# Down-projection weight sums: two of the four Winograd block sums moved from the vector engine to accumulating DMAs on the GpSimd queue, with new load order, semaphores and waits

A Trainium2 kernel in raw Bass, reviewed for correctness before it was run.

## The reference

~~~python
import math
import jax, jax.numpy as jnp
from jax import lax
import numpy as np
D_MODEL = 2048
BATCH = 1
SEQ = 512
DEPTH = 1
N_MIXERS = 2
NSA_HEADS = 16
NSA_GROUPS = 4
NSA_HEAD_DIM = 128
NSA_REP = NSA_HEADS // NSA_GROUPS
CMP_LEN = 32
CMP_STRIDE = 16
SEL_BLOCK = 64
N_SELECT = 16
WINDOW = 512
Q_BLOCK = 128
NSA_IN = NSA_HEADS * NSA_HEAD_DIM + 6 * NSA_GROUPS * NSA_HEAD_DIM + 3 * NSA_HEADS
ML_HEADS = 8
ML_V_DIM = D_MODEL // ML_HEADS
ML_QK_DIM = ML_V_DIM // 2
ML_CHUNK = 64
ML_IN = 2 * ML_HEADS * ML_QK_DIM + 2 * ML_HEADS * ML_V_DIM + 2 * ML_HEADS
D_FF = -(-8 * D_MODEL // (3 * 256)) * 256
EPS = 1e-6
NEG_INIT = -1e30
kernel_name = 'hybrid_nsa_mlstm_swiglu_trunk'
def rms_norm(x, g):
    x32 = x.astype(jnp.float32)
    y = x32 * lax.rsqrt(jnp.mean(x32 * x32, axis=-1, keepdims=True) + EPS)
    return (y * g.astype(jnp.float32)).astype(x.dtype)
def masked_softmax(s, mask):
    s = jnp.where(mask, s.astype(jnp.float32), -jnp.inf)
    m = jnp.max(s, axis=-1, keepdims=True)
    m = jnp.where(jnp.isfinite(m), m, 0.0)
    p = jnp.exp(s - m)
    return p / jnp.maximum(jnp.sum(p, axis=-1, keepdims=True), 1e-30)
def compress_kv(kv, pos, w1, b1, w2):
    B, S, G, dh = kv.shape
    n_cmp = (S - CMP_LEN) // CMP_STRIDE + 1
    idx = jnp.arange(n_cmp)[:, None] * CMP_STRIDE + jnp.arange(CMP_LEN)[None, :]
    blocks = kv[:, idx] + pos[None, None, :, None, :]
    blocks = jnp.transpose(blocks, (0, 1, 3, 2, 4)).reshape(B, n_cmp, G, CMP_LEN * dh)
    hdn = jax.nn.gelu(blocks @ w1 + b1)
    return hdn @ w2
def nsa_mixer(h, w_in, b_gate, q_g, k_g, cmp_pos, cmp_w1, cmp_b1, cmp_w2, w_out):
    B, S, _ = h.shape
    G, R, dh = NSA_GROUPS, NSA_REP, NSA_HEAD_DIM
    qd, kvd = NSA_HEADS * dh, G * dh
    proj = h @ w_in
    q = rms_norm(proj[..., :qd].reshape(B, S, G, R, dh), q_g)
    kv = proj[..., qd:qd + 6 * kvd].reshape(B, S, 6, G, dh)
    gates = jax.nn.sigmoid(proj[..., qd + 6 * kvd:] + b_gate).reshape(B, S, G, R, 3)
    k_cmp = rms_norm(compress_kv(kv[:, :, 0], cmp_pos[0], cmp_w1[0], cmp_b1[0], cmp_w2[0]), k_g[0])
    v_cmp = compress_kv(kv[:, :, 1], cmp_pos[1], cmp_w1[1], cmp_b1[1], cmp_w2[1])
    k_sel = rms_norm(kv[:, :, 2], k_g[1])
    v_sel = kv[:, :, 3]
    k_win = rms_norm(kv[:, :, 4], k_g[2])
    v_win = kv[:, :, 5]
    n_cmp = k_cmp.shape[1]
    n_sel = S // SEL_BLOCK
    k_top = min(N_SELECT, n_sel)
    cmp_start = jnp.arange(n_cmp) * CMP_STRIDE
    cmp_end = cmp_start + CMP_LEN - 1
    sel_start = jnp.arange(n_sel) * SEL_BLOCK
    overlap = ((cmp_start[:, None] < sel_start[None, :] + SEL_BLOCK)
               & (cmp_start[:, None] + CMP_LEN > sel_start[None, :])).astype(jnp.float32)
    ks_blk = jnp.transpose(k_sel.reshape(B, n_sel, SEL_BLOCK, G, dh), (0, 3, 1, 2, 4))
    vs_blk = jnp.transpose(v_sel.reshape(B, n_sel, SEL_BLOCK, G, dh), (0, 3, 1, 2, 4))
    kw_pad = jnp.pad(k_win, ((0, 0), (WINDOW, 0), (0, 0), (0, 0)))
    vw_pad = jnp.pad(v_win, ((0, 0), (WINDOW, 0), (0, 0), (0, 0)))
    scale = dh ** -0.5
    bi = jnp.arange(B)[:, None, None, None]
    gi = jnp.arange(G)[None, :, None, None]
    jj = jnp.arange(n_sel)
    def block(qb):
        s0 = qb * Q_BLOCK
        t = s0 + jnp.arange(Q_BLOCK)
        qx = lax.dynamic_slice_in_dim(q, s0, Q_BLOCK, axis=1)
        gx = lax.dynamic_slice_in_dim(gates, s0, Q_BLOCK, axis=1)
        s = jnp.einsum('bqgrd,bcgd->bgrqc', qx, k_cmp) * scale
        p_cmp = masked_softmax(s, cmp_end[None, :] <= t[:, None])
        o_cmp = jnp.einsum('bgrqc,bcgd->bqgrd', p_cmp.astype(v_cmp.dtype), v_cmp)
        imp = jnp.einsum('bgrqc,cj->bgqj', p_cmp, overlap)
        cur = t // SEL_BLOCK
        valid = jj[None, :] <= cur[:, None]
        forced = (jj[None, :] == 0) | (jj[None, :] == cur[:, None]) | (jj[None, :] == cur[:, None] - 1)
        score = jnp.where(valid, jnp.where(forced, jnp.inf, imp), -jnp.inf)
        top_val, top_idx = lax.top_k(score, k_top)
        blk_ok = top_val > -jnp.inf
        kg = ks_blk[bi, gi, top_idx]
        vg = vs_blk[bi, gi, top_idx]
        s = jnp.einsum('bqgrd,bgqknd->bgrqkn', qx, kg) * scale
        key_pos = top_idx[..., None] * SEL_BLOCK + jnp.arange(SEL_BLOCK)
        smask = blk_ok[..., None] & (key_pos <= t[None, None, :, None, None])
        nk = k_top * SEL_BLOCK
        p = masked_softmax(s.reshape(B, G, R, Q_BLOCK, nk), smask.reshape(B, G, 1, Q_BLOCK, nk))
        o_sel = jnp.einsum('bgrqm,bgqmd->bqgrd', p.astype(vg.dtype), vg.reshape(B, G, Q_BLOCK, nk, dh))
        kw = lax.dynamic_slice_in_dim(kw_pad, s0, WINDOW + Q_BLOCK, axis=1)
        vw = lax.dynamic_slice_in_dim(vw_pad, s0, WINDOW + Q_BLOCK, axis=1)
        pos = s0 - WINDOW + jnp.arange(WINDOW + Q_BLOCK)
        wmask = (pos[None, :] >= 0) & (pos[None, :] <= t[:, None]) & (t[:, None] - pos[None, :] < WINDOW)
        s = jnp.einsum('bqgrd,bkgd->bgrqk', qx, kw) * scale
        p = masked_softmax(s, wmask)
        o_win = jnp.einsum('bgrqk,bkgd->bqgrd', p.astype(vw.dtype), vw)
        return gx[..., 0:1] * o_cmp + gx[..., 1:2] * o_sel + gx[..., 2:3] * o_win
    out = lax.map(block, jnp.arange(S // Q_BLOCK))
    out = jnp.moveaxis(out, 0, 1).reshape(B, S, NSA_HEADS * dh)
    return out @ w_out
def mlstm_mixer(h, w_in, b_if, out_g, w_out):
    B, S, _ = h.shape
    H, dk, dv, L = ML_HEADS, ML_QK_DIM, ML_V_DIM, ML_CHUNK
    nc = S // L
    proj = (h @ w_in).astype(jnp.float32)
    cuts = [H * dk, 2 * H * dk, 2 * H * dk + H * dv, 2 * H * dk + 2 * H * dv, 2 * H * dk + 2 * H * dv + H]
    q, k, v, o, ig, fg = jnp.split(proj, cuts, axis=-1)
    b_if = b_if.astype(jnp.float32)
    ig = ig + b_if[:H]
    lf = jax.nn.log_sigmoid(fg + b_if[H:])
    def chunks(a, d):
        return jnp.transpose(a.reshape(B, nc, L, H, d), (1, 0, 3, 2, 4))
    qc = chunks(q, dk)
    kc = chunks(k * dk ** -0.5, dk)
    vc = chunks(v, dv)
    igc = jnp.transpose(ig.reshape(B, nc, L, H), (1, 0, 3, 2))
    lfc = jnp.transpose(lf.reshape(B, nc, L, H), (1, 0, 3, 2))
    tril = jnp.tril(jnp.ones((L, L), dtype=bool))
    def step(carry, xs):
        C, n, m = carry
        qx, kx, vx, ix, fx = xs
        b = jnp.cumsum(fx, axis=-1)
        D = jnp.where(tril, b[..., :, None] - b[..., None, :] + ix[..., None, :], -jnp.inf)
        m_inter = b + m[..., None]
        m_t = jnp.maximum(m_inter, jnp.max(D, axis=-1))
        A = jnp.exp(D - m_t[..., None]) * jnp.einsum('bhtd,bhsd->bhts', qx, kx)
        dec = jnp.exp(m_inter - m_t)
        num = jnp.einsum('bhts,bhsv->bhtv', A, vx) + dec[..., None] * jnp.einsum('bhtd,bhdv->bhtv', qx, C)
        den = jnp.sum(A, axis=-1) + dec * jnp.einsum('bhtd,bhd->bht', qx, n)
        hx = num / jnp.maximum(jnp.abs(den), jnp.exp(-m_t))[..., None]
        b_last = b[..., -1]
        g = b_last[..., None] - b + ix
        m_new = jnp.maximum(b_last + m, jnp.max(g, axis=-1))
        w = jnp.exp(g - m_new[..., None])
        cd = jnp.exp(b_last + m - m_new)
        C = cd[..., None, None] * C + jnp.einsum('bhs,bhsd,bhsv->bhdv', w, kx, vx)
        n = cd[..., None] * n + jnp.einsum('bhs,bhsd->bhd', w, kx)
        return (C, n, m_new), hx
    init = (jnp.zeros((B, H, dk, dv), jnp.float32), jnp.zeros((B, H, dk), jnp.float32),
            jnp.full((B, H), NEG_INIT, jnp.float32))
    _, hs = lax.scan(step, init, (qc, kc, vc, igc, lfc))
    hs = jnp.transpose(hs, (1, 0, 3, 2, 4)).reshape(B, S, H, dv)
    hs = rms_norm(hs, out_g.reshape(H, dv)).reshape(B, S, H * dv)
    y = jax.nn.sigmoid(o) * hs
    return y.astype(h.dtype) @ w_out
def swiglu(h, wg, wu, wd):
    return (jax.nn.silu(h @ wg) * (h @ wu)) @ wd
def setup_inputs(seed: int = 0) -> dict:
    key = jax.random.key(seed)
    ks = jax.random.split(key, 24)
    n_nsa = sum(1 for i in range(DEPTH) if i % N_MIXERS == 0)
    n_ml = sum(1 for i in range(DEPTH) if i % N_MIXERS == 1)
    dh = NSA_HEAD_DIM
    f32 = jnp.float32
    def nrm(k, shape, scale):
        return jax.random.normal(k, shape, f32) * scale
    f_bias = jnp.linspace(3.0, 6.0, ML_HEADS, dtype=f32)
    b_if = jnp.concatenate([nrm(ks[14], (n_ml, ML_HEADS), 0.1),
                            f_bias[None, :] + nrm(ks[15], (n_ml, ML_HEADS), 0.1)], axis=-1)
    return {
        'x': nrm(ks[0], (BATCH, SEQ, D_MODEL), 1.0),
        'norm_mix_g': 1.0 + nrm(ks[1], (DEPTH, D_MODEL), 0.02),
        'norm_ffn_g': 1.0 + nrm(ks[2], (DEPTH, D_MODEL), 0.02),
        'nsa_w_in': nrm(ks[3], (n_nsa, D_MODEL, NSA_IN), D_MODEL ** -0.5),
        'nsa_b_gate': nrm(ks[4], (n_nsa, 3 * NSA_HEADS), 0.1),
        'nsa_q_norm_g': 1.0 + nrm(ks[5], (n_nsa, dh), 0.02),
        'nsa_k_norm_g': 1.0 + nrm(ks[6], (n_nsa, 3, dh), 0.02),
        'nsa_cmp_pos': nrm(ks[7], (n_nsa, 2, CMP_LEN, dh), 0.1),
        'nsa_cmp_w1': nrm(ks[8], (n_nsa, 2, CMP_LEN * dh, dh), (CMP_LEN * dh) ** -0.5),
        'nsa_cmp_b1': nrm(ks[9], (n_nsa, 2, dh), 0.02),
        'nsa_cmp_w2': nrm(ks[10], (n_nsa, 2, dh, dh), dh ** -0.5),
        'nsa_w_out': nrm(ks[11], (n_nsa, NSA_HEADS * dh, D_MODEL), (NSA_HEADS * dh) ** -0.5),
        'ml_w_in': nrm(ks[12], (n_ml, D_MODEL, ML_IN), D_MODEL ** -0.5),
        'ml_b_if': b_if,
        'ml_out_norm_g': 1.0 + nrm(ks[13], (n_ml, ML_HEADS * ML_V_DIM), 0.02),
        'ml_w_out': nrm(ks[16], (n_ml, ML_HEADS * ML_V_DIM, D_MODEL), (ML_HEADS * ML_V_DIM) ** -0.5),
        'ffn_w_gate': nrm(ks[17], (DEPTH, D_MODEL, D_FF), D_MODEL ** -0.5),
        'ffn_w_up': nrm(ks[18], (DEPTH, D_MODEL, D_FF), D_MODEL ** -0.5),
        'ffn_w_down': nrm(ks[19], (DEPTH, D_FF, D_MODEL), D_FF ** -0.5),
    }
def reference(x, norm_mix_g, norm_ffn_g, nsa_w_in, nsa_b_gate, nsa_q_norm_g, nsa_k_norm_g,
              nsa_cmp_pos, nsa_cmp_w1, nsa_cmp_b1, nsa_cmp_w2, nsa_w_out,
              ml_w_in, ml_b_if, ml_out_norm_g, ml_w_out,
              ffn_w_gate, ffn_w_up, ffn_w_down):
    for i in range(DEPTH):
        j = i // N_MIXERS
        h = rms_norm(x, norm_mix_g[i])
        if i % N_MIXERS == 0:
            x = x + nsa_mixer(h, nsa_w_in[j], nsa_b_gate[j], nsa_q_norm_g[j], nsa_k_norm_g[j],
                              nsa_cmp_pos[j], nsa_cmp_w1[j], nsa_cmp_b1[j], nsa_cmp_w2[j], nsa_w_out[j])
        else:
            x = x + mlstm_mixer(h, ml_w_in[j], ml_b_if[j], ml_out_norm_g[j], ml_w_out[j])
        h = rms_norm(x, norm_ffn_g[i])
        x = x + swiglu(h, ffn_w_gate[i], ffn_w_up[i], ffn_w_down[i])
    return x
_drawn_inputs = setup_inputs
def setup_inputs(seed=0):
    import zlib
    import numpy as np
    out = dict(_drawn_inputs(seed))
    spreads = {}
    factors = {'norm_mix_g': 8.0,
     'norm_ffn_g': 3.832,
     'nsa_b_gate': 7.011,
     'nsa_q_norm_g': 8.0,
     'nsa_k_norm_g': 8.0,
     'nsa_cmp_b1': 8.0}
    for name, (base, spread) in spreads.items():
        noise = np.random.default_rng([zlib.crc32(name.encode()), seed]).standard_normal(out[name].shape)
        drawn = base * np.exp(spread * noise) if base else spread * noise
        out[name] = __import__('jax').numpy.asarray(drawn.astype(out[name].dtype))
    for name, factor in factors.items():
        out[name] = (out[name] * factor).astype(out[name].dtype)
    return out
~~~

## The kernel before

This version passed the check below.

Parts that the change does not touch are left out, as marked.

~~~python
import concourse.bass as bass
from concourse import mybir
from contextlib import ExitStack
P = 128
S, D = 512, 2048
HEADS, GROUPS, DH = 16, 4, 128
REP = HEADS // GROUPS
CMP_LEN, CMP_STRIDE = 32, 16
N_CMP = (S - CMP_LEN) // CMP_STRIDE + 1
CPAD = 32
SEL_BLOCK, N_SELECT, WINDOW = 64, 16, 512
D_FF = 5632
EPS = 1e-6
MASKED = -2.0 ** 100
FLOOR = -2.0 ** 66
TT = S // P
KD = D // P
QCOL = 0
KVCOL = [HEADS * DH + n * GROUPS * DH for n in range(6)]
GATECOL = HEADS * DH + 6 * GROUPS * DH
NG = 3 * HEADS
UNIT = 1024
RAW, RING = 2, 4
CMP_UNITS = 13
P0, P_UNITS = 2 * CMP_UNITS, 16
A0 = P0 + GROUPS * P_UNITS
B0 = A0 + 24
F0 = B0 + 8
SLABS = D_FF // 512
G_UNITS, QUAD, DOWN = 16, 7, 14
TURN = G_UNITS + DOWN
UPS = [("g", j) for j in range(G_UNITS)]
MIXED = [("g", 0), ("g", 1), ("d", 0), ("d", 1)] \
    + [e for r in range(6) for e in (("g", 2 + r), ("d", 2 + 2 * r), ("d", 3 + 2 * r))] + UPS[8:]
DOWNS = [("d", j) for j in range(DOWN)]
PAIRS = (SLABS - 3) // 2
T3_DONE, T1_DONE, T2_DONE, T4_DONE = 1, 2, 3, 4
S1, S2, S3, N4, M0A, M1A, M1B = range(7)
LEFT = [M0A, M1A, S2, S1, S3, N4, M1B]
LAST = GROUPS - 1
OWN = LAST * REP
STEPS = REP * 2 * TT
HEAD_FILL = [0, 1, 2, 3]
FILL_P = [[4, 5, 6], [7], [], [8], [9], [], [10], [11], [12], [13], [14], [15], [], [], [16], [17],
          [18], [19], [20], [21], [22, 23], [], [24], [25], [26], [], [27], [28], [], [], [29], [30]]
TAIL_P = [31]
FILL_A = [[4, 5], []] + [[h + 6 * c for h in half] for c in range(6) for half in ([6, 7], [8, 9], [10, 11], [])] \
    + [[42], [43], [], [], [44], [45]]
TAIL_A, END_A = [46], 47
V_AT, K_AT, Q_AT = (next(i for i, f in enumerate(FILL_P) if u in f) for u in (7, 15, 23))
KSUM_AT, KB_AT, KB2_AT, QSUM_AT, KSPLIT_AT = 13, 17, 19, 26, STEPS - 2
assert S // SEL_BLOCK <= N_SELECT and WINDOW >= S
assert sum(FILL_P, HEAD_FILL) + TAIL_P == list(range(2 * P_UNITS)) and len(FILL_P) == STEPS
assert sum(FILL_A, HEAD_FILL) + TAIL_A + [END_A] == list(range(48)) and len(FILL_A) == STEPS
def nsa_swiglu_block(nc, x, mix_g, ffn_g, w_in, b_gate, q_g, k_g, cmp_pos, cmp_w1, cmp_b1, cmp_w2,
                     w_out, w_gate, w_up, w_down, out):
    f32, f32r, bf16 = mybir.dt.float32, mybir.dt.float32r, mybir.dt.bfloat16
    ACT, ALU, AX = mybir.ActivationFunctionType, mybir.AluOpType, mybir.AxisListType
    NC4 = N_CMP * GROUPS
    ctx = ExitStack()
    with ctx:
        def sb(name, shape, dt=f32):
            return ctx.enter_context(nc.sbuf_tensor(name, shape, dt))
        def over(name, shape, at, dt=f32):
            return nc.alloc_sbuf_tensor_at(name, shape, dt, offset=at)
        def sem(name):
            return ctx.enter_context(nc.semaphore(name))
# ... lines 68 to 77 left out
        CB = [P, CMP_STRIDE, S // CMP_STRIDE + 2, GROUPS]
# ... lines 79 to 81 left out
        opsh, opsl = over("opsh", [P, 2, QUAD, 256], q_at, f32r), over("opsl", [P, 2, QUAD, 256], q_at + 14 * 1024, f32r)
        t3 = over("t3", [P, UNIT], q_at + 28 * 1024)
        down = over("down", [P, 4, UNIT], q_at + 40 * 1024)
        stage_at = nc.sbuf_base
        kst, vst = sb("kst", [P, 2, S]), sb("vst", [P, 2, S])
# ... lines 87 to 89 left out
        PT_AT = [0, 3, 6, 4]
# ... lines 91 to 121 left out
        ps = ctx.enter_context(nc.psum_tensor("ps", [P, 8, S], f32))
# ... lines 123 to 137 left out
        c_hi, c_lo, hb_ready, gelu_done = sem("c_hi"), sem("c_lo"), sem("hb_ready"), sem("gelu_done")
        kc_done, kc_sq, kc_raw, kcsum_done, kc_den = (sem(n) for n in ("kc_done", "kc_sq", "kc_raw", "kcsum_done", "kc_den"))
        kc_root, kc_diag, kcb_done, kc_norm = sem("kc_root"), sem("kc_diag"), sem("kcb_done"), sem("kc_norm")
        kc_hi, kc_lo, vc_done, vc_hi, vc_ready = (sem(n) for n in ("kc_hi", "kc_lo", "vc_done", "vc_hi", "vc_ready"))
        vst_ready, ksq_ready, kst_ready, ksum_done = sem("vst_ready"), sem("ksq_ready"), sem("kst_ready"), sem("ksum_done")
        k_den, k_root, kdiag_ready, kb_done, k_norm = (sem(n) for n in ("k_den", "k_root", "kdiag_ready", "kb_done", "k_norm"))
        q_hi, q_lo, qsq_ready, qsum_done = sem("q_hi"), sem("q_lo"), sem("qsq_ready"), sem("qsum_done")
        q_den, rqn_ready, k_hi, k_lo, v_hi, v_lo = (sem(n) for n in ("q_den", "rqn_ready", "k_hi", "k_lo", "v_hi", "v_lo"))
        group_ready, cs_done, cs_ready, c_exp, pc_ready = (sem(n) for n in ("group_ready", "cs_done", "cs_ready", "c_exp", "pc_ready"))
        trc_done, ptc_hi, ptc_ready = sem("trc_done"), sem("ptc_hi"), sem("ptc_ready")
        s_done, nb_ready, exp_done, p_ready = sem("s_done"), sem("nb_ready"), sem("exp_done"), sem("p_ready")
        tr_done, pt_hi, pt_lo, pv_done, o_ready = (sem(n) for n in ("tr_done", "pt_hi", "pt_lo", "pv_done", "o_ready"))
        ot_hi, ot_lo, own_hi, own_lo = sem("ot_hi"), sem("ot_lo"), sem("own_hi"), sem("own_lo")
        x2a_added, x2b_added, x2_sq = sem("x2a_added"), sem("x2b_added"), sem("x2_sq")
        h2_ready, h2T_banks, h2T_hi, h2T_lo = sem("h2_ready"), sem("h2T_banks"), sem("h2T_hi"), sem("h2T_lo")
        r2_den, r2_root, r2_diag, rb_done = sem("r2_den"), sem("r2_root"), sem("r2_diag"), sem("rb_done")
        gs_ready, silu_done, m_ready, m_hi, m_lo = (sem(n) for n in ("gs_ready", "silu_done", "m_ready", "m_hi", "m_lo"))
        down_loaded = [sem(f"down_loaded{i}") for i in range(4)]
        sums_ready, m_sums = sem("sums_ready"), sem("m_sums")
        y_added, stored = sem("y_added"), sem("stored")
        w_in_v = w_in[0].rearrange("(q k p) c -> q p k c", k=4, p=P)
        w_in_8 = w_in[0].rearrange("(q k p) c -> q p k c", k=8, p=P)
        w_gate_v = w_gate[0].rearrange("(q k p) c -> q p k c", k=4, p=P)
        w_up_v = w_up[0].rearrange("(q k p) c -> q p k c", k=4, p=P)
        w1_v = cmp_w1[0].rearrange("t (j l p) c -> t j p l c", l=8, p=P)
        w_out_v = w_out[0].rearrange("(q k p) c -> q p k c", k=4, p=P)
        w_down_v = w_down[0].rearrange("(s b c p) n -> c p s b n", b=2, c=2, p=P)
        def wait(eng, s, base, per=0, i=0):
            eng.wait_ge(s, i * per + base if per else base)
        def ended(halves):
            return [w // 2 for w in halves if w % 2]
        class Own:
            def __init__(self, eng):
                self.eng, self.base, self.local, self.per, self.i = eng, 0, 0, 0, 0
            def done(self, ins):
                ins.then_inc(vector_done, 1)
                self.local += 1
# ... lines 175 to 183 left out
        H_BANKS = [0, 1, 2, 3, 4, 5, 6, 7, 2, 3, 4, 5, 6, 7, 2, 3]
        def proj_bank(p, part):
            return 2 if isinstance(p, int) and p == 0 and part % 2 == 0 else 6
        def pt_tiles(i, pt):
            t, bk = i % TT, bank(4 + i % 2)
# ... lines 189 to 194 left out
        def operands_at(order, j):
            if order is DOWNS or order is UPS or j == G_UNITS - 1:
                return ("g", j)
            return ("d", DOWN - 1)
        block = ctx.enter_context(nc.Block())
        @block.sync
        def _(sp):
            def unit(n, halves, per=0, i=0):
                if n >= RAW:
                    wait(sp, lo_ready, n - RAW + 1, per, i)
                for dst, src in halves:
                    sp.dma_start(dst, src).then_inc(raw_loaded[n % RAW], 16)
            def k_halves(n, src, k):
                dst = raw[:, n % RAW, :].rearrange("p (k c) -> p k c", k=k)
                return [(dst[:, a:a + k // 2, :], src[:, a:a + k // 2, :]) for a in (0, k // 2)]
            def column_halves(n, src_a, src_b):
                dst = raw[:, n % RAW, :].rearrange("p (k c) -> p k c", k=4)
                return [(dst[:, :, 0:P], src_a), (dst[:, :, P:2 * P], src_b)]
            def group_units(first, per, g, g1):
                for b, (ca, cb) in enumerate(((KVCOL[3], KVCOL[5]), (KVCOL[2], KVCOL[4]))):
# ... lines 215 to 223 left out
            for t in range(TT):
                sp.dma_start(x_rows[:, t, :], x[0, t * P:(t + 1) * P, :]).then_inc(x_loaded[t], 16)
                if t == 0:
                    sp.dma_start(gain_row[:, :], mix_g.to_broadcast([P, D])).then_inc(gain_loaded, 16)
            for ty in range(2):
                n = ty * CMP_UNITS
# ... lines 230 to 234 left out
                unit(n, k_halves(n, w_in_8[ty][:, :, GATECOL + NG - P:GATECOL + NG], 8))
                for j in range(4):
                    unit(n + 1 + j, k_halves(n + 1 + j, w1_v[ty, j], 8))
            group_units(P0, 0, 0, 0)
            with sp.Fori(0, LAST) as g:
                group_units(P0 + P_UNITS, P_UNITS, g, g + 1)
            for c in range(8):
                for q in range(3):
                    n = A0 + 3 * c + q
                    unit(n, k_halves(n, w_out_v[q][:, :, c * 256:(c + 1) * 256], 4))
            for c in range(8):
                unit(B0 + c, k_halves(B0 + c, w_out_v[3][:, :, c * 256:(c + 1) * 256], 4))
            def up_unit(n, s, i, j):
                b, q, w = j // 8, j % 8 // 2, (w_gate_v, w_up_v)[j % 2]
                src = w[q][:, :, bass.ds(i * 1024 + s * 512 + b * 256, 256)]
                for dst, half in k_halves(n, src, 4):
                    sp.dma_start(dst, half).then_inc(raw_loaded[n % RAW], 16)
            def down_block(r, s, i, quad):
                c, col = r // 2, quad * 1024 + r % 2 * 512
                for b in range(2):
                    src = w_down_v[c][:, bass.ds(i * 2 + s, 1), b, col:col + 512].rearrange("p s n -> p (s n)")
                    sp.dma_start(down[:, r, b * 512:(b + 1) * 512], src).then_inc(down_loaded[r], 16)
            def ffn_loads(order, n0, s, i):
                for p, (kind, j) in enumerate(order):
                    if kind == "g":
                        if s < SLABS - 1 or j + RAW < G_UNITS:
                            wait(sp, lo_ready, n0 + p + 1, 2 * TURN, i)
                            up_unit(F0 + j, s + (j + RAW) // G_UNITS, i, (j + RAW) % G_UNITS)
                        if ("d", 0) not in order and j == 12:
                            sp.wait_ge(rb_done, 1)
                            for r in (0, 2, 1, 3):
                                down_block(r, 0, 0, 0)
                        continue
                    quad, o = j // QUAD, j % QUAD
                    if o in (2, 3, 5, 6) and (s < SLABS or quad == 0):
                        wait(sp, lo_ready, n0 + p + 1, 2 * TURN, i)
                        down_block({2: 0, 3: 1, 5: 3, 6: 2}[o], s - 1 + quad, i, 1 - quad)
            for j in range(RAW):
                sp.wait_ge(lo_ready, F0 + j - RAW + 1)
                up_unit(F0 + j, 0, 0, j)
            ffn_loads(UPS, F0, 0, 0)
            with sp.Fori(0, PAIRS) as i:
                for h in range(2):
                    ffn_loads(MIXED, F0 + G_UNITS + h * TURN, 1 + h, i)
            for s in (SLABS - 2, SLABS - 1):
                ffn_loads(MIXED, F0 + G_UNITS + (s - 1) * TURN, s, 0)
            ffn_loads(DOWNS, F0 + G_UNITS + (SLABS - 1) * TURN, SLABS, 0)
            out_v = out[0].rearrange("(t p) d -> p t d", p=P)
            for quad in range(2):
                for done, row, half in ((2, 0, 0), (5, 2, 1), (6, 0, 1), (7, 2, 0)):
                    at = (slice(None), slice(row, row + 2), slice(quad * 1024 + half * 512, quad * 1024 + half * 512 + 512))
                    sp.wait_ge(y_added, (SLABS - 1) * DOWN + quad * QUAD + done)
                    sp.dma_start(out_v[at], x2[at]).then_inc(stored, 16)
            sp.wait_ge(stored, 128)
        @block.gpsimd
        def _(pool):
            pool.dma_start(rows[0:64, :], cmp_pos[0].rearrange("t l d -> (t l) d")).then_inc(rows_loaded, 16)
            pool.dma_start(rows[64:66, :], cmp_b1[0]).then_inc(rows_loaded, 16)
            pool.dma_start(rows[66:67, :], q_g).then_inc(rows_loaded, 16)
            pool.dma_start(rows[67:70, :], k_g[0]).then_inc(rows_loaded, 16)
            pool.memset(ident[:, :], 0.0).then_inc(zeroed, 1)
            pool.memset(causal[:, :], 0.0).then_inc(zeroed, 1)
            pool.memset(causal_cmp[:, :, :], 0.0).then_inc(zeroed, 1)
            pool.memset(inv128[:, :], 1.0 / P).then_inc(zeroed, 1)
            pool.memset(neg_half[:, :], -0.5).then_inc(zeroed, 1)
            pool.memset(kch[:, :, :].bitcast(f32), 0.0).then_inc(zeroed, 1)
            pool.memset(kcl[:, :, :].bitcast(f32), 0.0).then_inc(zeroed, 1)
            pool.memset(hdn3[:, :, :, N_CMP:], 0.0).then_inc(zeroed, 1)
            pool.wait_ge(zeroed, 8)
            pool.affine_select(out=ident[:, :], in_=ident[:, :], compare_op=ALU.not_equal, fill=1.0, base=0,
                               pattern=[[-1, P]], channel_multiplier=1).then_inc(consts_ready, 1)
            pool.affine_select(out=causal[:, :], in_=causal[:, :], compare_op=ALU.is_ge, fill=MASKED, base=0,
                               pattern=[[-1, P]], channel_multiplier=1).then_inc(consts_ready, 1)
            pool.affine_select(out=causal_cmp[:, :, :], in_=causal_cmp[:, :, :], compare_op=ALU.is_ge,
                               fill=MASKED, base=-(CMP_LEN - 1), pattern=[[P, TT], [-CMP_STRIDE, CPAD]],
                               channel_multiplier=1).then_inc(consts_ready, 1)
            pool.dma_start(bgate[:, :], b_gate.to_broadcast([P, NG])).then_inc(bgate_loaded, 16)
            pool.dma_start(w2[:, :, :], cmp_w2[0].rearrange("t p d -> p t d")).then_inc(w2_loaded, 16)
            def inverse_root(ap, done):
                n, m = ap.shape
                pool.tensor_tensor(ap, ap, neg_half[0:n, 0:1].to_broadcast([n, m]), ALU.pow).then_inc(done, 1)
            for t in range(TT):
                pool.wait_ge(rms_den, t + 1)
                inverse_root(rr[:, t:t + 1], rms_root)
            pool.wait_ge(kc_den, 1)
            inverse_root(krr[0:NC4, 0:1], kc_root)
            def group_roots(p):
                wait(pool, k_den, 1, 1, p)
                inverse_root(krr[:, :], k_root)
                for b in range(2):
                    wait(pool, q_den, b + 1, 2, p)
                    inverse_root(rqn[:, b * 2 * TT:(b + 1) * 2 * TT], rqn_ready)
            group_roots(0)
            with pool.Fori(0, LAST) as g:
                group_roots(g + 1)
            for t in range(TT):
                if t < OWN // TT:
                    pool.wait_ge(ot_lo, 2 * t + 2)
                pool.dma_start(x2[:, t, :], x[0, t * P:(t + 1) * P, :]).then_inc(x2_loaded, 16)
            pool.dma_start(gain_row[:, :], ffn_g.to_broadcast([P, D])).then_inc(gain2_loaded, 16)
            pool.wait_ge(r2_den, 1)
            inverse_root(rr[:, :], r2_root)
        @block.scalar
        def _(act):
            def copy(dst, src):
                return nc.scalar.activation(dst, src, ACT.Copy)
            def square(dst, src):
                return nc.scalar.activation(dst, src, ACT.Square)
            def split(n, per=0, i=0):
                wait(act, raw_loaded[n % RAW], 32 * (n // RAW + 1), 32 * per // RAW, i)
                if n >= RING:
                    wait(act, units_used, n - RING + 1, per, i)
                copy(wh[:, n % RING, :], raw[:, n % RAW, :]).then_inc(hi_ready, 1)
            def sum_squares(t):
                act.wait_ge(x_loaded[t], 16)
                if t >= 2:
                    act.wait_ge(ss_done, t - 1)
                nc.scalar.activation(x_sq[:, t % 2, :], x_rows[:, t, :], ACT.Square,
                                     accum_out=ss[:, t:t + 1]).then_inc(ss_done, 1)
            def hidden_columns(t):
                for q in range(4):
# ... lines 356 to 370 left out
            for ty in range(2):
                for j in range(CMP_UNITS):
# ... lines 373 to 389 left out
                    if j == CMP_UNITS - 1:
                        act.wait_ge(hb_ready, ty + 1)
                        src = bank(4)[:, GROUPS:GROUPS + NC4]
                        if ty == 0:
                            dsts = [hdn[:, :, :].rearrange("p c g -> p (c g)")]
                        else:
                            src = src.rearrange("p (c g) -> p g c", g=GROUPS)
                            dsts = [hdn3[:, :, r, 0:N_CMP] for r in range(3)]
                        for dst in dsts:
                            last = nc.scalar.activation(dst, src, ACT.Gelu_apprx_tanh, bias=hb[:, ty:ty + 1])
                        last.then_inc(gelu_done, 1)
            def values_out(per, i, p):
# ... lines 402 to 408 left out
            def queries_out(per, i, p, h0):
                wait(act, units_used, P0 + 12 + 2 * h0, per, i)
                if h0 == 0:
                    wait(act, kb_done, 2, 2, p)
                else:
                    wait(act, qsum_done, 1, 2, p)
                for h in (h0, h0 + 1):
# ... lines 416 to 444 left out
            def attention(g, fill, tail, last):
# ... lines 446 to 455 left out
                def pt_part(i):
                    wait(act, tr_done, i + 1, STEPS, g)
                    if i >= TT and i % TT == 0:
                        wait(act, pv_done, i // TT, 2 * REP, g)
                    for dst, src in pt_tiles(i, pth):
                        last = copy(dst, src)
                    last.then_inc(pt_hi, 1)
                def head_out(h):
                    wait(act, pv_done, 2 * (h + 1), 2 * REP, g)
                    if last:
                        copy(hTh[:, OWN + h, :], bank(1)).then_inc(own_hi, 1)
                    else:
                        copy(ot[:, bass.ds(g * REP + h, 1), :].rearrange("p a b -> p (a b)"), bank(1))\
                            .then_inc(o_ready, 1)
                def first_out(q):
                    copy(hTh[:, 2 * q:2 * q + 2, :], ot[:, 2 * q:2 * q + 2, :]).then_inc(ot_hi, 1)
                def after(j):
                    ends = () if last else (V_AT, K_AT, Q_AT)
                    return ([] if j in ends else ended(fill[j])) + (ended(fill[j - 1]) if j - 1 in ends else [])
                def splits(units):
                    for u in units:
                        if last:
                            split(A0 + u + RING)
                        else:
                            split(P0 + P_UNITS + u + RING, P_UNITS, g)
                if last:
# ... lines 482 to 514 left out
                head_out(REP - 1)
                splits(ended(tail + [END_A] if last else tail))
                if not last:
                    values_split(g + 1)
            with act.Fori(0, LAST) as g:
                attention(g, FILL_P, TAIL_P, False)
            attention(LAST, FILL_A, TAIL_A, True)
# ... lines 522 to 525 left out
            for c in range(4):
# ... lines 527 to 529 left out
                split(B0 + 2 * c + 1 + RING)
                for t in range(TT):
                    act.wait_ge(x2b_added, 4 * c + 4)
                    if c or t:
                        act.wait_ge(x2_sq, 4 * c + t)
                    nc.scalar.activation(pbuf[:, 0, :], x2[:, t, c * 512:(c + 1) * 512], ACT.Square,
                                         accum_out=ss[:, 4 * c + t:4 * c + t + 1]).then_inc(x2_sq, 1)
            def up_split(n, s, i, j):
                r = F0 + s * G_UNITS + j
                wait(act, raw_loaded[r % RAW], 32 * (r // RAW + 1), 64 * G_UNITS // RAW, i)
                wait(act, units_used, n - RING + 1, 2 * TURN, i)
                copy(wh[:, n % RING, :], raw[:, r % RAW, :]).then_inc(hi_ready, 1)
            def down_split(n, s, i, j):
                turn, o = 2 * (s - 1) + j // QUAD, j % QUAD
                if o in (0, 1, 5):
                    r = (0, 2, 0, 0, 0, 3)[o]
                    wait(act, down_loaded[r], 32 * (turn + 1), 128, i)
                    src = down[:, r, :]
                else:
                    src, done = {2: (down[:, 0, :], T2_DONE), 3: (down[:, 1, :], T1_DONE), 4: (t3[:, :], T3_DONE),
                                 6: (down[:, 2, :], T4_DONE)}[o]
                    wait(act, sums_ready, 4 * turn + done, 16, i)
                wait(act, units_used, n - RING + 1, 2 * TURN, i)
                copy(wh[:, n % RING, :], src).then_inc(hi_ready, 1)
            def slab(order, after, n0, s, i):
                ahead = [(s, e) for e in order] + [(s + 1, e) for e in after]
                for p, (kind, j) in enumerate(order):
                    if s == 0 and j == 1:
                        hidden_part(3)
                    if kind == "g" and j in (6, 14):
                        wait(act, gs_ready, 2 * s + j // 8 + 1, 4, i)
                        nc.scalar.activation(ffn_work[:, 0:2, :], ffn_work[:, 0:2, :], ACT.Silu).then_inc(silu_done, 1)
                    for b in range(2):
                        if (kind, j) == operands_at(order, 8 * b + 7):
                            wait(act, m_ready, 2 * s + b + 1, 4, i)
                            wait(act, units_used, n0 + p + 1, 2 * TURN, i)
                            copy(opsh[:, b, M0A, :], ffn_work[:, 2, 0:256]).then_inc(m_hi, 1)
                            copy(opsh[:, b, M1A:M1B + 1, :].rearrange("p o c -> p (o c)"), ffn_work[:, 3, :]).then_inc(m_hi, 1)
                            wait(act, m_sums, 2 * s + b + 1, 4, i)
                            copy(opsh[:, b, S1:N4 + 1, :].rearrange("p o c -> p (o c)"),
                                 ffn_work[:, 0:2, :].rearrange("p a c -> p (a c)")).then_inc(m_hi, 1)
                    if p + RING < len(ahead):
                        turn, (what, unit) = ahead[p + RING]
                        (up_split if what == "g" else down_split)(n0 + p + RING, turn, i, unit)
            slab(UPS, MIXED[:RING], F0, 0, 0)
            with act.Fori(0, PAIRS) as i:
                for h in range(2):
                    slab(MIXED, MIXED[:RING], F0 + G_UNITS + h * TURN, 1 + h, i)
            slab(MIXED, MIXED[:RING], F0 + G_UNITS + (SLABS - 3) * TURN, SLABS - 2, 0)
            slab(MIXED, DOWNS[:RING], F0 + G_UNITS + (SLABS - 2) * TURN, SLABS - 1, 0)
            slab(DOWNS, [], F0 + G_UNITS + (SLABS - 1) * TURN, SLABS, 0)
        @block.vector
        def _(dve):
            own = Own(dve)
            def lo(dst, src, hi, done):
                nc.vector.tensor_tensor(dst, src, hi.bitcast(f32), ALU.subtract).then_inc(done, 1)
            def split(n, per=0, i=0):
                wait(dve, hi_ready, n + 1, per, i)
# ... lines 588 to 590 left out
            def norm(t):
                dve.wait_ge(ss_done, t + 1)
                nc.vector.tensor_scalar(rr[:, t:t + 1], ss[:, t:t + 1], 1.0 / D, EPS, ALU.mult, ALU.add)\
                    .then_inc(rms_den, 1)
                if t == 0:
# ... lines 596 to 616 left out
            for ty in range(2):
                for j in range(CMP_UNITS):
# ... lines 619 to 643 left out
                    if n == CMP_UNITS + 2:
                        dve.wait_ge(kcsum_done, 1)
                        nc.vector.tensor_scalar(krr[0:NC4, 0:1], bank(7)[0:NC4, 0:1], EPS, P ** -2.0, ALU.add, ALU.mult)\
                            .then_inc(kc_den, 1)
                    if n == CMP_UNITS + 4:
# ... lines 649 to 660 left out
                    if j == CMP_UNITS - 1:
                        dve.wait_ge(units_used, n + 1)
                        own.done(nc.vector.tensor_tensor(hb[:, ty:ty + 1], bank(4)[:, 0:1], cols[:, 64 + ty:65 + ty],
                                                         ALU.add))
                        own.settle()
                        nc.vector.tensor_tensor(hb[:, ty:ty + 1], bank(4)[:, S // 4:S // 4 + 1], hb[:, ty:ty + 1],
                                                ALU.add).then_inc(hb_ready, 1)
            def keys_out(p):
                for b in range(2):
# ... lines 670 to 672 left out
            def keys_den(p):
                wait(dve, ksum_done, 1, 1, p)
                nc.vector.tensor_scalar(krr[:, :], bank(0)[:, 0:8], EPS, P ** -2.0, ALU.add, ALU.mult)\
                    .then_inc(k_den, 1)
            def keys_diag(p):
# ... lines 678 to 689 left out
            def queries_den(p, h0):
                wait(dve, qsum_done, h0 // 2 + 1, 2, p)
                at = slice(h0 * TT, (h0 + 2) * TT)
                nc.vector.tensor_scalar(rqn[:, at], bank(0)[:, at], EPS, float(DH), ALU.add, ALU.mult)\
                    .then_inc(q_den, 1)
            def keys_split(p):
# ... lines 696 to 701 left out
            for u in range(P_UNITS):
# ... lines 703 to 722 left out
                if u == 2:
                    dve.wait_ge(gates_done, 1)
                    dve.wait_ge(bgate_loaded, 16)
                    nc.vector.tensor_tensor(gates[:, :, :], bank(4).rearrange("p (t c) -> p t c", t=TT)[:, :, P - NG:P],
                                            bgate[:, :].rearrange("p (a c) -> p a c", a=1).to_broadcast([P, TT, NG]),
                                            ALU.add).then_inc(gate_arg, 1)
                if u == 3:
                    dve.wait_ge(gate_exp, 1)
# ... lines 731 to 738 left out
            def attention(g, fill, tail, last):
# ... lines 740 to 754 left out
                def splits(units):
                    for u in units:
                        if last and u % 3 == 2:
# ... lines 758 to 760 left out
                            for b in range(2):
                                at = x2[:, 2 * b:2 * b + 2, u // 3 * 256:(u // 3 + 1) * 256]
                                nc.vector.tensor_tensor(at, at, bank(6 + b).rearrange("p (t c) -> p t c", t=2),
                                                        ALU.add).then_inc(x2a_added, 1)
                        if last:
                            split(A0 + u + RING)
# ... lines 767 to 833 left out
                def pt_part(i):
                    wait(dve, pt_hi, i + 1, STEPS, g)
                    for (dst, src), (hi, _) in zip(pt_tiles(i, ptl), pt_tiles(i, pth)):
                        last_ = nc.vector.tensor_tensor(dst, src, hi.bitcast(f32), ALU.subtract)
                    last_.then_inc(pt_lo, 1)
                maximum(0)
# ... lines 840 to 884 left out
                if last:
                    dve.wait_ge(own_hi, REP)
                    lo(hTl[:, OWN + REP - 1, :], bank(1), hTh[:, OWN + REP - 1, :], own_lo)
                else:
                    queries_out(g + 1, 2)
                splits(ended(tail + [END_A] if last else tail))
            with dve.Fori(0, LAST) as g:
                own.enter(g, DVE_GROUP)
                attention(g, FILL_P, TAIL_P, False)
# ... lines 894 to 899 left out
            for c in range(4):
                for half in range(2):
                    u = 2 * c + half
                    dve.wait_ge(units_used, B0 + u + 1)
                    for b in range(2):
                        at = x2[:, 2 * b:2 * b + 2, u * 256:(u + 1) * 256]
                        nc.vector.tensor_tensor(at, at, bank(4 + 2 * half + b).rearrange("p (t c) -> p t c", t=2),
                                                ALU.add).then_inc(x2b_added, 1)
                    if half == 0:
                        split(B0 + u + RING)
# ... lines 910 to 920 left out
            dve.wait_ge(x2_sq, 16)
            own.done(nc.vector.reduce_sum(rr[:, :], ss[:, :].rearrange("p (c t) -> p t c", t=TT), axis=AX.X))
            own.settle()
            own.done(nc.vector.tensor_scalar(rr[:, :], rr[:, :], 1.0 / D, EPS, ALU.mult, ALU.add))
            own.settle()
            nc.vector.tensor_scalar(rr[:, :], rr[:, :], P ** -2.0, None, ALU.mult).then_inc(r2_den, 1)
            dve.wait_ge(r2_root, 1)
            for t in range(TT):
                last = nc.vector.tensor_scalar(diag[:, t, :], ident[:, :], rr[:, t:t + 1], None, ALU.mult)
            last.then_inc(r2_diag, 1)
            def up_split(n, s, i, j):
                wait(dve, hi_ready, n + 1, 2 * TURN, i)
                lo(wl[:, n % RING, :], raw[:, (F0 + s * G_UNITS + j) % RAW, :], wh[:, n % RING, :], lo_ready)
            def add(out_, a, b):
                nc.vector.tensor_tensor(out_, a, b, ALU.add).then_inc(sums_ready, 1)
            def down_split(n, s, i, j):
                turn, o = 2 * (s - 1) + j // QUAD, j % QUAD
                if o == 2:
                    wait(dve, sums_ready, 4 * turn + T1_DONE, 16, i)
                    add(down[:, 0, :], down[:, 1, :], down[:, 3, :])
                    wait(dve, sums_ready, 4 * turn + T2_DONE, 16, i)
                    add(down[:, 2, :], down[:, 0, :], down[:, 2, :])
                src = (down[:, 0, :], down[:, 2, :], down[:, 0, :], down[:, 1, :], t3[:, :], down[:, 3, :], down[:, 2, :])[o]
                wait(dve, hi_ready, n + 1, 2 * TURN, i)
                lo(wl[:, n % RING, :], src, wh[:, n % RING, :], lo_ready)
                if o == 1:
                    wait(dve, down_loaded[1], 32 * (turn + 1), 128, i)
                    wait(dve, down_loaded[3], 32 * (turn + 1), 128, i)
                    add(t3[:, :], down[:, 1, :], down[:, 3, :])
                    add(down[:, 1, :], down[:, 0, :], down[:, 1, :])
            def down_out(n, s, i, j):
                quad, o = j // QUAD, j % QUAD
                before = 14 * (s - 1) + QUAD * quad
                row, half, op, after = ((0, 0, ALU.add, 0), (0, 0, ALU.add, 1), (0, 1, ALU.subtract, 0), (2, 1, ALU.add, 0),
                                        (2, 1, ALU.subtract, 4), (0, 1, ALU.add, 3), (2, 0, ALU.add, 0))[o]
                at = x2[:, row:row + 2, quad * 1024 + half * 512:quad * 1024 + half * 512 + 512]
                wait(dve, units_used, n + 1, 2 * TURN, i)
                if after:
                    wait(dve, y_added, before + after, 2 * DOWN, i)
                nc.vector.tensor_tensor(at, at, ps[:, down_bank(j):down_bank(j) + 2, :], op).then_inc(y_added, 1)
            def slab(order, after, n0, s, i):
                ahead = [(s, e) for e in order] + [(s + 1, e) for e in after]
                both = rbc[:, :].rearrange("p (a c) -> p a c", a=1).to_broadcast([P, 2, S])
                for p, (kind, j) in enumerate(order):
                    n, b = n0 + p, j // 8
                    if kind == "d":
                        down_out(n, s, i, j)
                    if s == 0 and j == 1:
# ... lines 969 to 989 left out
                    for b in range(2):
                        if (kind, j) == operands_at(order, 8 * b + 7):
# ... lines 992 to 1000 left out
                            own.settle()
                            nc.vector.tensor_tensor(n4, m1a, s2, ALU.add).then_inc(m_sums, 1)
                            wait(dve, m_hi, 6 * s + 3 * b + 3, 12, i)
                            lo(opsl[:, b, S1:N4 + 1, :].rearrange("p o c -> p (o c)"),
                               ffn_work[:, 0:2, :].rearrange("p a c -> p (a c)"),
                               opsh[:, b, S1:N4 + 1, :].rearrange("p o c -> p (o c)"), m_lo)
                    if p + RING < len(ahead):
                        turn, (what, unit) = ahead[p + RING]
                        (up_split if what == "g" else down_split)(n + RING, turn, i, unit)
            slab(UPS, MIXED[:RING], F0, 0, 0)
            with dve.Fori(0, PAIRS) as i:
                own.enter(i, 12)
                for h in range(2):
                    slab(MIXED, MIXED[:RING], F0 + G_UNITS + h * TURN, 1 + h, i)
                own.leave(PAIRS)
            slab(MIXED, MIXED[:RING], F0 + G_UNITS + (SLABS - 3) * TURN, SLABS - 2, 0)
            slab(MIXED, DOWNS[:RING], F0 + G_UNITS + (SLABS - 2) * TURN, SLABS - 1, 0)
            slab(DOWNS, [], F0 + G_UNITS + (SLABS - 1) * TURN, SLABS, 0)
        @block.tensor
        def _(pe):
# ... lines 1021 to 1084 left out
            for ty in range(2):
                for j in range(CMP_UNITS):
# ... lines 1087 to 1090 left out
                    if j < 8:
                        for half in range(2):
                            columns_half(n, j % 4, half, 2 * (j // 4) + half)
                    elif j == 8:
                        for kk in range(8):
                            k, at = 8 * ty + kk, slice(kk * P, (kk + 1) * P)
# ... lines 1097 to 1387 left out
DVE_GROUP = 4 + 5 + 4 + 3 * STEPS
_INS = ['x', 'norm_mix_g', 'norm_ffn_g', 'nsa_w_in', 'nsa_b_gate', 'nsa_q_norm_g', 'nsa_k_norm_g', 'nsa_cmp_pos',
        'nsa_cmp_w1', 'nsa_cmp_b1', 'nsa_cmp_w2', 'nsa_w_out', 'ffn_w_gate', 'ffn_w_up', 'ffn_w_down']
_OUTS = [((1, 512, 2048), 'float32')]
def kernel(**inputs):
# ... lines 1393 to 1398 left out
    for name in _INS:
        a = _np.ascontiguousarray(inputs[name])
        arrays[f"in_{name}_dram"] = a
        args.append(nc.dram_tensor(f"in_{name}_dram", a.shape, _mybir.dt.from_np(a.dtype), kind="ExternalInput").ap())
    for i, (shape, dtype) in enumerate(_OUTS):
        dt = _mybir.dt.from_np(_np.dtype(dtype))
        args.append(nc.dram_tensor(f"out_{i}_dram", shape, dt, kind="ExternalOutput").ap())
# ... lines 1406 to 1410 left out
~~~

## The change

The change takes work off the vector engine in the FFN down projection. T1 = B11 + B12 and T3 = B12 + B22 are no longer `tensor_tensor` adds. The GpSimd queue forms them with accumulating DMAs: `down[:, 0]` is added into `down[:, 1]`, and `down[:, 3]` is added into `t3`, which the sync engine now pre-loads with a second copy of B12. T2 and T4 stay on the vector engine, so `sums_ready` counts two per turn, and the new semaphores `t1_summed` and `t3_summed` tell the consumers when the moved sums are ready.

~~~diff
--- before.py
+++ after.py
@@ -33,11 +33,12 @@
 MIXED = [("g", 0), ("g", 1), ("d", 0), ("d", 1)] \
     + [e for r in range(6) for e in (("g", 2 + r), ("d", 2 + 2 * r), ("d", 3 + 2 * r))] + UPS[8:]
 DOWNS = [("d", j) for j in range(DOWN)]
 PAIRS = (SLABS - 3) // 2
-T3_DONE, T1_DONE, T2_DONE, T4_DONE = 1, 2, 3, 4
+T2_DONE, T4_DONE = 1, 2
 S1, S2, S3, N4, M0A, M1A, M1B = range(7)
 LEFT = [M0A, M1A, S2, S1, S3, N4, M1B]
+W12_COPY = 4
 LAST = GROUPS - 1
 OWN = LAST * REP
 STEPS = REP * 2 * TT
 HEAD_FILL = [0, 1, 2, 3]
@@ -152,8 +153,9 @@
         h2_ready, h2T_banks, h2T_hi, h2T_lo = sem("h2_ready"), sem("h2T_banks"), sem("h2T_hi"), sem("h2T_lo")
         r2_den, r2_root, r2_diag, rb_done = sem("r2_den"), sem("r2_root"), sem("r2_diag"), sem("rb_done")
         gs_ready, silu_done, m_ready, m_hi, m_lo = (sem(n) for n in ("gs_ready", "silu_done", "m_ready", "m_hi", "m_lo"))
         down_loaded = [sem(f"down_loaded{i}") for i in range(4)]
+        t3_loaded, t3_summed, t1_summed = sem("t3_loaded"), sem("t3_summed"), sem("t1_summed")
         sums_ready, m_sums = sem("sums_ready"), sem("m_sums")
         y_added, stored = sem("y_added"), sem("stored")
         w_in_v = w_in[0].rearrange("(q k p) c -> q p k c", k=4, p=P)
         w_in_8 = w_in[0].rearrange("(q k p) c -> q p k c", k=8, p=P)
@@ -249,27 +251,29 @@
                 src = w[q][:, :, bass.ds(i * 1024 + s * 512 + b * 256, 256)]
                 for dst, half in k_halves(n, src, 4):
                     sp.dma_start(dst, half).then_inc(raw_loaded[n % RAW], 16)
             def down_block(r, s, i, quad):
+                dst, done = (t3[:, :], t3_loaded) if r == W12_COPY else (down[:, r, :], down_loaded[r])
+                r = 1 if r == W12_COPY else r
                 c, col = r // 2, quad * 1024 + r % 2 * 512
                 for b in range(2):
                     src = w_down_v[c][:, bass.ds(i * 2 + s, 1), b, col:col + 512].rearrange("p s n -> p (s n)")
-                    sp.dma_start(down[:, r, b * 512:(b + 1) * 512], src).then_inc(down_loaded[r], 16)
+                    sp.dma_start(dst[:, b * 512:(b + 1) * 512], src).then_inc(done, 16)
             def ffn_loads(order, n0, s, i):
                 for p, (kind, j) in enumerate(order):
                     if kind == "g":
                         if s < SLABS - 1 or j + RAW < G_UNITS:
                             wait(sp, lo_ready, n0 + p + 1, 2 * TURN, i)
                             up_unit(F0 + j, s + (j + RAW) // G_UNITS, i, (j + RAW) % G_UNITS)
                         if ("d", 0) not in order and j == 12:
                             sp.wait_ge(rb_done, 1)
-                            for r in (0, 2, 1, 3):
+                            for r in (0, 1, 3, W12_COPY, 2):
                                 down_block(r, 0, 0, 0)
                         continue
                     quad, o = j // QUAD, j % QUAD
-                    if o in (2, 3, 5, 6) and (s < SLABS or quad == 0):
+                    if o >= 2 and (s < SLABS or quad == 0):
                         wait(sp, lo_ready, n0 + p + 1, 2 * TURN, i)
-                        down_block({2: 0, 3: 1, 5: 3, 6: 2}[o], s - 1 + quad, i, 1 - quad)
+                        down_block({2: 0, 3: 1, 4: W12_COPY, 5: 3, 6: 2}[o], s - 1 + quad, i, 1 - quad)
             for j in range(RAW):
                 sp.wait_ge(lo_ready, F0 + j - RAW + 1)
                 up_unit(F0 + j, 0, 0, j)
             ffn_loads(UPS, F0, 0, 0)
@@ -333,8 +337,17 @@
                 pool.dma_start(x2[:, t, :], x[0, t * P:(t + 1) * P, :]).then_inc(x2_loaded, 16)
             pool.dma_start(gain_row[:, :], ffn_g.to_broadcast([P, D])).then_inc(gain2_loaded, 16)
             pool.wait_ge(r2_den, 1)
             inverse_root(rr[:, :], r2_root)
+            def block_sums(i):
+                wait(pool, down_loaded[0], 32, 32, i)
+                wait(pool, down_loaded[1], 32, 32, i)
+                pool.dma_start(down[:, 1, :], down[:, 0, :], accum_op=ALU.add).then_inc(t1_summed, 16)
+                wait(pool, down_loaded[3], 32, 32, i)
+                wait(pool, t3_loaded, 32, 32, i)
+                pool.dma_start(t3[:, :], down[:, 3, :], accum_op=ALU.add).then_inc(t3_summed, 16)
+            with pool.Fori(0, 2 * SLABS) as i:
+                block_sums(i)
         @block.scalar
         def _(act):
             def copy(dst, src):
                 return nc.scalar.activation(dst, src, ACT.Copy)
@@ -544,12 +557,14 @@
                 if o in (0, 1, 5):
                     r = (0, 2, 0, 0, 0, 3)[o]
                     wait(act, down_loaded[r], 32 * (turn + 1), 128, i)
                     src = down[:, r, :]
+                elif o in (3, 4):
+                    src, done = ((down[:, 1, :], t1_summed), (t3[:, :], t3_summed))[o - 3]
+                    wait(act, done, 16 * (turn + 1), 64, i)
                 else:
-                    src, done = {2: (down[:, 0, :], T2_DONE), 3: (down[:, 1, :], T1_DONE), 4: (t3[:, :], T3_DONE),
-                                 6: (down[:, 2, :], T4_DONE)}[o]
-                    wait(act, sums_ready, 4 * turn + done, 16, i)
+                    src, done = (down[:, 0, :], T2_DONE) if o == 2 else (down[:, 2, :], T4_DONE)
+                    wait(act, sums_ready, 2 * turn + done, 8, i)
                 wait(act, units_used, n - RING + 1, 2 * TURN, i)
                 copy(wh[:, n % RING, :], src).then_inc(hi_ready, 1)
             def slab(order, after, n0, s, i):
                 ahead = [(s, e) for e in order] + [(s + 1, e) for e in after]
@@ -935,20 +950,15 @@
                 nc.vector.tensor_tensor(out_, a, b, ALU.add).then_inc(sums_ready, 1)
             def down_split(n, s, i, j):
                 turn, o = 2 * (s - 1) + j // QUAD, j % QUAD
                 if o == 2:
-                    wait(dve, sums_ready, 4 * turn + T1_DONE, 16, i)
+                    wait(dve, t1_summed, 16 * (turn + 1), 64, i)
                     add(down[:, 0, :], down[:, 1, :], down[:, 3, :])
-                    wait(dve, sums_ready, 4 * turn + T2_DONE, 16, i)
+                    wait(dve, sums_ready, 2 * turn + T2_DONE, 8, i)
                     add(down[:, 2, :], down[:, 0, :], down[:, 2, :])
                 src = (down[:, 0, :], down[:, 2, :], down[:, 0, :], down[:, 1, :], t3[:, :], down[:, 3, :], down[:, 2, :])[o]
                 wait(dve, hi_ready, n + 1, 2 * TURN, i)
                 lo(wl[:, n % RING, :], src, wh[:, n % RING, :], lo_ready)
-                if o == 1:
-                    wait(dve, down_loaded[1], 32 * (turn + 1), 128, i)
-                    wait(dve, down_loaded[3], 32 * (turn + 1), 128, i)
-                    add(t3[:, :], down[:, 1, :], down[:, 3, :])
-                    add(down[:, 1, :], down[:, 0, :], down[:, 1, :])
             def down_out(n, s, i, j):
                 quad, o = j // QUAD, j % QUAD
                 before = 14 * (s - 1) + QUAD * quad
                 row, half, op, after = ((0, 0, ALU.add, 0), (0, 0, ALU.add, 1), (0, 1, ALU.subtract, 0), (2, 1, ALU.add, 0),
~~~

## The check

The check is the build for the chip, then a run in the instruction-level simulator with its race detector on. The run must end, and the outputs must be finite and agree with the reference within bounds. The ways it can end:

A. it passes
B. a data race: two accesses to the same memory (SBUF, PSUM or DRAM) that nothing orders, a PSUM bank conflict among them
C. a semaphore race: a wait that different increments can meet, or an increment or clear that is not ordered with a wait and can change what the wait sees
D. deadlock or hang: instructions wait on each other for ever, whether the build finds the cycle, the simulator stops, or the run times out
E. NaN or inf turns up in an output or on the way
F. wrong values: finite, but they differ from the reference by more than the check allows
G. a read of memory that was never written or still holds another tile's data, or an access out of bounds
H. the build refuses the kernel: no space, an operand or instruction that the hardware rules do not allow, or a check of the builder such as low-precision accumulation
I. the chip stops the program with an error

## The review, before the run

**Turn counts.** Turns are `2 * (s - 1) + j // QUAD` for s = 1..11, so 0..21. The pool loop runs `2 * SLABS` = 22 trips.
- Loads: one set comes from the `j == 12` place. One more set follows each turn except the last, because of `s < SLABS or quad == 0`. That makes 22 sets of two DMAs, so each `down_loaded[r]` and `t3_loaded` gains 32 per turn, which matches `32, 32, i`.
- One trip of the `PAIRS` loop covers four turns. The strides are 64 for `t1_summed` and `t3_summed` and 8 for `sums_ready`. All agree.

**down[:, 0].** The T1 DMA reads it after `down_loaded[0]`. The vector engine overwrites it with T2 only after `wait(dve, t1_summed, 16 * (turn + 1), 64, i)`. ScalarE's o = 0 read is covered by `hi_ready`. The next load waits for the `lo_ready` of o = 2. Safe.

**down[:, 1].** The DMA accumulates after `down_loaded[0]` and `down_loaded[1]`. ScalarE's o = 3 copy and the vector T2 add both wait for `t1_summed`. The reload waits for the `lo_ready` of o = 3, which follows both. Safe.

**t3.** It is loaded, then accumulated after `t3_loaded` and `down_loaded[3]`, then read at o = 4 behind `t3_summed`. The reload comes after the `lo_ready` of o = 4. The first load now lands earlier than the old first vector write, after `rb_done` and 13 FFN splits. The overlay's previous owner is in omitted lines. `down` was already loaded at this point, so this is a small residual doubt.

**down[:, 3], write after read.** The reload waits for the `lo_ready` of o = 5. That follows the o = 4 `hi_ready`, which followed `t3_summed`, so the accumulating DMA has finished reading. Safe.

**down[:, 3], read after write.** This place deserves the least trust. The vector engine still runs `add(down[:, 0, :], down[:, 1, :], down[:, 3, :])` at o = 2, which reads B22 directly.
- Before the change, `wait(dve, down_loaded[3], 32 * (turn + 1), 128, i)` stood in the o = 1 branch. It covered the T3 add and also this later add. The change deletes it together with the T3 add.
- The replacement is `t1_summed`. In `block_sums` the T1 DMA is issued after the waits on `down_loaded[0]` and `down_loaded[1]` only. `wait(pool, down_loaded[3], 32, 32, i)` comes after that DMA, so `t1_summed` carries nothing about B22 of the same turn.
- In trip 0, `t1_summed` can reach 16 with `down_loaded[3]` still at 0. In trip i, the pool has seen only 32·i on it.
- ScalarE waits for `down_loaded[3]` only at o = 5. The vector engine does not wait for `t3_summed` before o = 2.
- The other path is `hi_ready` of o = 1, which implies `down_loaded[2]`. Block 3 is issued before block 2 on the sync queue, both in `(0, 1, 3, W12_COPY, 2)` and in steady state. Issue order is not completion order, however. The Trainium skill's page "DMA: Bandwidth & Descriptors" says completion is not FIFO per issuing engine and that only the full completion count shows that a transfer's data landed.

So the DMA write of `down[:, 3, :]` and the vector read have no happens-before edge. In simulated time the data has probably landed, so the values may be right, but a race detector that follows semaphores should report the pair at turn 0.

**Other checks.**
- Deadlock: pool waits need only loads gated by the previous turn's splits. The sync engine's extra o = 4 wait is on a unit that precedes it. No cycle.
- Semaphore races: the next turn's increments are gated behind this turn's consumers. Safe.
- Hardware rules: an fp32 accumulating DMA from GpSimd, SBUF to SBUF, no cast. The same skill page ties accumulation to this queue. Legal.
- Numerics: same fp32 sums with the same signs. `t3` is fully written before the accumulate reads it.
- T2 to T4 on the vector engine is still ordered by `2 * turn + T2_DONE`.

A 13%, B 78%, C 2%, D 2%, E 0.5%, F 1%, G 1.5%, H 1.5%, I 0.5%.

Forecast: B.

## The result

The version failed with a data race.

~~~text
RaceCondition: Single-core race (core 0)
WRITE(down_56) without proper synchronization with prior op READ(down_56) which is DVE instruction #1292, but this WRITE is only synchronized with DVE instructions through #1291.
Prior Instruction I-5019 : DVE TensorTensor wait:S[hi_ready]>=R[DVE_tmp_5016] out=[dt.float32r@wl_set+2048:[[4096, 128], [1, 1024]]] in=[dt.float32@down_56_set:[[4096, 128], [1, 1024]], dt.float32@wh_set+2048:[[4096, 128], [1, 1024]]] op=AluOpType.subtract  update:S[lo_ready]++1
Current Instruction I-5038 : DVE TensorTensor wait:S[t1_summed]>=R[DVE_tmp_5035] out=[dt.float32@down_56_set:[[4096, 128], [1, 1024]]] in=[dt.float32@down_56_set+1024:[[4096, 128], [1, 1024]], dt.float32@down_56_set+3072:[[4096, 128], [1, 1024]]] op=AluOpType.add  update:S[sums_ready]++1
~~~

## The repair

A later version passed the same check. Against the failing version:

~~~diff
--- before.py
+++ after.py
@@ -332,27 +332,25 @@
             with pool.Fori(0, LAST) as g:
                 group_roots(g + 1)
             for t in range(TT):
                 if t < OWN // TT:
                     pool.wait_ge(ot_lo, 2 * t + 2)
                 pool.dma_start(x2[:, t, :], x[0, t * P:(t + 1) * P, :]).then_inc(x2_loaded, 16)
             pool.dma_start(gain_row[:, :], ffn_g.to_broadcast([P, D])).then_inc(gain2_loaded, 16)
             pool.wait_ge(r2_den, 1)
             inverse_root(rr[:, :], r2_root)
-            def block_sums(i):
-                wait(pool, down_loaded[0], 32, 32, i)
-                wait(pool, down_loaded[1], 32, 32, i)
+            for turn in range(2 * SLABS):
+                pool.wait_ge(down_loaded[0], 32 * (turn + 1))
+                pool.wait_ge(down_loaded[1], 32 * (turn + 1))
                 pool.dma_start(down[:, 1, :], down[:, 0, :], accum_op=ALU.add).then_inc(t1_summed, 16)
-                wait(pool, down_loaded[3], 32, 32, i)
-                wait(pool, t3_loaded, 32, 32, i)
+                pool.wait_ge(down_loaded[3], 32 * (turn + 1))
+                pool.wait_ge(t3_loaded, 32 * (turn + 1))
                 pool.dma_start(t3[:, :], down[:, 3, :], accum_op=ALU.add).then_inc(t3_summed, 16)
-            with pool.Fori(0, 2 * SLABS) as i:
-                block_sums(i)
         @block.scalar
         def _(act):
             def copy(dst, src):
                 return nc.scalar.activation(dst, src, ACT.Copy)
             def square(dst, src):
                 return nc.scalar.activation(dst, src, ACT.Square)
             def split(n, per=0, i=0):
                 wait(act, raw_loaded[n % RAW], 32 * (n // RAW + 1), 32 * per // RAW, i)
                 if n >= RING:
@@ -945,18 +943,19 @@
             last.then_inc(r2_diag, 1)
             def up_split(n, s, i, j):
                 wait(dve, hi_ready, n + 1, 2 * TURN, i)
                 lo(wl[:, n % RING, :], raw[:, (F0 + s * G_UNITS + j) % RAW, :], wh[:, n % RING, :], lo_ready)
             def add(out_, a, b):
                 nc.vector.tensor_tensor(out_, a, b, ALU.add).then_inc(sums_ready, 1)
             def down_split(n, s, i, j):
                 turn, o = 2 * (s - 1) + j // QUAD, j % QUAD
                 if o == 2:
+                    wait(dve, lo_ready, n, 2 * TURN, i)
                     wait(dve, t1_summed, 16 * (turn + 1), 64, i)
                     add(down[:, 0, :], down[:, 1, :], down[:, 3, :])
                     wait(dve, sums_ready, 2 * turn + T2_DONE, 8, i)
                     add(down[:, 2, :], down[:, 0, :], down[:, 2, :])
                 src = (down[:, 0, :], down[:, 2, :], down[:, 0, :], down[:, 1, :], t3[:, :], down[:, 3, :], down[:, 2, :])[o]
                 wait(dve, hi_ready, n + 1, 2 * TURN, i)
                 lo(wl[:, n % RING, :], src, wh[:, n % RING, :], lo_ready)
             def down_out(n, s, i, j):
                 quad, o = j // QUAD, j % QUAD
~~~

## Which parts matter

Each of these was run through the same check:

- only the part of the repair at lines 341 to 349 (from `def block_sums(i):`) of the failing version: failed with a data race, as before
- only the part of the repair at lines 954 to 954 (from `wait(dve, t1_summed, 16 * (turn + 1), 64, i)`) of the failing version: passed the check

## Why

The race is inside the vector engine, on `down[:, 0, :]`. It is a write after a read by the same engine.

**The two accesses.** At o = 0, `lo(wl[:, n % RING, :], src, wh[:, n % RING, :], lo_ready)` reads `src`, which is `down[:, 0, :]`. This is I-5019. At o = 2, `add(down[:, 0, :], down[:, 1, :], down[:, 3, :])` overwrites the same bytes. This is I-5038. The checker does not take vector program order as proof that the read has finished.

**What ordered them before.** T1 was a vector add in the o = 1 branch, issued after both `lo` calls. The o = 2 branch waited for its increment through `wait(dve, sums_ready, 4 * turn + T1_DONE, 16, i)`. That wait delivered T1, and it also proved that the earlier vector reads were complete.

**What the change did.** The replacement, `wait(dve, t1_summed, 16 * (turn + 1), 64, i)`, is met by a DMA on the GpSimd queue. That DMA waits for `down_loaded[0]` and `down_loaded[1]`, whose loads were gated by splits issued before this turn's. It says nothing about this turn's o = 0 read. The last `hi_ready` wait does not reach it either. For unit n at o = 2, that wait concerned unit n - 1. ScalarE had then waited for `units_used` ≥ n - RING, which covers units up to n - 5. ScalarE's `down_loaded[2]` wait at o = 1 leads back to splits issued before this turn's. The o = 0 unit is n - 3.

**Which turn.** The register waits place the pair inside the `PAIRS` loop. F0 is 122, and d0 and d7 stand at positions 2 and 12 of `MIXED`. The o = 0 units are therefore 140, 150, 170 and 180, in ring slots 0, 2, 2 and 0; a trip adds 60, which keeps the slots. `wl_set+2048` is slot 2, so the unit is 150 or 170.
- For unit 170, the `own.settle()` at g15 stands between the read and the write.
- The same holds for unit 140.
- This points to unit 150: h = 0, second quad. The body of `settle` is left out, so this is likely, not proved.

**The repair.** `wait(dve, lo_ready, n, 2 * TURN, i)` waits until all splits of units before n are complete, the o = 0 split included. The run with only this part passed. It is a real ordering of the read before the write, not a way to quiet the checker. The second add, into `down[:, 2, :]`, already waits for T2, which follows the o = 1 read.

The unrolled GpSimd loop has nothing to do with the fault: alone it failed as before. It computes the same wait values.

**B22.** The passing run with the one line left `wait(pool, down_loaded[3], 32, 32, i)` after the T1 DMA and gave the vector engine no wait on `down_loaded[3]`. The B22 pair was therefore not reported. Whether the checker orders it by the sync queue is not settled. Nor is it settled which edge gave the "through #1291" bound.

## On a chip

Harm on a chip from the reported pair looks unlikely, and no run shows any. The Trainium skill's page "VectorE: DVE Perf Modes" measures stale same-engine read after write, not write after read, and one intervening vector operation removed that effect. VectorE's queue is strictly in order, and the code issues at least the splits of units n - 2 and n - 1 between the read and the write.

## The review in hindsight

The letter was right, but the cause was not. The step that went wrong is the paragraph on `down[:, 0]`: "The vector engine overwrites it with T2 only after `wait(dve, t1_summed, 16 * (turn + 1), 64, i)`. ScalarE's o = 0 read is covered by `hi_ready`." It then closed with "Safe". It listed the DMA and ScalarE as readers and left out the vector engine's own `lo` at o = 0. The `src` tuple shows that read: its first entry is `down[:, 0, :]`. The deleted wait on `T1_DONE` was a wait on the engine's own later instruction, and its replacement came from another queue. Asking what else that wait had proved would have shown the gap.

The forecast rested instead on `down[:, 3]`, to be reported "at turn 0". The run with only the `lo_ready` wait passed with that pair unchanged, so the check does not object to it.

The page cited there also says something that the review did not use. "DMA: Bandwidth & Descriptors" says each engine's semaphore increment lands only after every earlier write from that engine. The example it gives of completion out of order is a later DMA on fewer engines. Blocks 3 and 2 have the same 128-row shape, so by that page both use 16 engines, and block 2's full count would cover block 3. A wait on `down_loaded[3]` itself would not need that argument.

## What to carry to other kernels

When an operation moves from one engine to another queue, the old wait may have done two jobs: delivering the result, and proving that earlier instructions of the waiting engine had finished. List every earlier access of the overwritten buffer, including those by the engine that overwrites it, and find a wait that covers each. Under this race detector, program order on one engine did not order a write after a read; a wait on that engine's own completion semaphore did.
